# Multi-head latent attention pipeline: softmax factor diagonals, latent query and key splitting, and normaliser timing rescheduled across the Scalar, GpSimd and Vector engines

A Trainium2 kernel in raw Bass, reviewed for correctness before it was run.

## The reference

~~~python
import math
import jax, jax.numpy as jnp
from jax import lax
import numpy as np
D_MODEL = 1024
BATCH = 1
SEQ = 512
DEPTH = 2
HEAD_DIM = 64
QBLOCK = 128
N_A = 8
N_B = 8
N_B_KV = 2
WINDOW = 128
N_C = 8
N_IDX = 8
D_IDX = 32
TOPK_MAX = 256
N_D = 8
Q_LORA = 256
KV_LORA = 128
QK_NOPE = 64
QK_ROPE = 32
V_DIM = 64
ROPE_THETA = 10000.0
REL_BUCKETS = 32
REL_MAX_EXACT = 16
REL_MAX_DIST = 128
REL_SLOTS = N_B + N_C
D_FF = 4 * D_MODEL
EPS = 1e-6
EVEN_SIZES = (N_A * HEAD_DIM, N_A * HEAD_DIM, N_A * HEAD_DIM, N_A,
              N_B * HEAD_DIM, N_B_KV * HEAD_DIM, N_B_KV * HEAD_DIM)
EVEN_IN = sum(EVEN_SIZES)
EVEN_OUT = N_A * HEAD_DIM + N_B * HEAD_DIM
ODD_SIZES = (N_C * HEAD_DIM, HEAD_DIM, HEAD_DIM,
             N_IDX * D_IDX, D_IDX, N_IDX,
             Q_LORA, KV_LORA, QK_ROPE)
ODD_IN = sum(ODD_SIZES)
ODD_OUT = N_C * HEAD_DIM + N_D * V_DIM
kernel_name = "hybrid_fox_swa_dsa_mla_trunk"
def _split(h, sizes):
    outs, off = [], 0
    for s in sizes:
        outs.append(h[..., off:off + s])
        off += s
    return outs
def _rmsnorm(x, g):
    xf = x.astype(jnp.float32)
    y = xf * lax.rsqrt(jnp.mean(xf * xf, axis=-1, keepdims=True) + EPS)
    return (y * g.astype(jnp.float32)).astype(x.dtype)
def _t5_bucket(n):
    nf = n.astype(jnp.float32)
    large = REL_MAX_EXACT + (jnp.log(jnp.maximum(nf, float(REL_MAX_EXACT)) / REL_MAX_EXACT)
                             / math.log(REL_MAX_DIST / REL_MAX_EXACT)
                             * (REL_BUCKETS - REL_MAX_EXACT)).astype(jnp.int32)
    large = jnp.minimum(large, REL_BUCKETS - 1)
    return jnp.where(n < REL_MAX_EXACT, n, large)
def _rope_tables(S, dim):
    pos = jnp.arange(S, dtype=jnp.float32)
    inv = ROPE_THETA ** (-jnp.arange(0, dim, 2, dtype=jnp.float32) / dim)
    ang = pos[:, None] * inv[None, :]
    return jnp.cos(ang), jnp.sin(ang)
def _rope(x, cos, sin):
    half = x.shape[-1] // 2
    x1, x2 = x[..., :half], x[..., half:]
    c = cos[None, :, None, :].astype(x.dtype)
    s = sin[None, :, None, :].astype(x.dtype)
    return jnp.concatenate([x1 * c - x2 * s, x1 * s + x2 * c], axis=-1)
def _blocked_causal_attn(q, k, v, log_f_cum=None):
    B, S, H, dq = q.shape
    nb = S // QBLOCK
    scale = dq ** -0.5
    key_pos = jnp.arange(S)
    q_blocks = q.reshape(B, nb, QBLOCK, H, dq).transpose(1, 0, 2, 3, 4)
    starts = jnp.arange(nb) * QBLOCK
    if log_f_cum is not None:
        F_keys = log_f_cum.transpose(0, 2, 1)
        F_blocks = log_f_cum.reshape(B, nb, QBLOCK, H).transpose(1, 0, 2, 3)
        xs = (q_blocks, starts, F_blocks)
    else:
        xs = (q_blocks, starts)
    def one_block(blk):
        qb, start = blk[0], blk[1]
        logits = jnp.einsum("bqhd,bshd->bhqs", qb, k).astype(jnp.float32) * scale
        if log_f_cum is not None:
            Fq = blk[2].astype(jnp.float32).transpose(0, 2, 1)
            logits = logits + Fq[..., None] - F_keys[:, :, None, :].astype(jnp.float32)
        q_pos = start + jnp.arange(QBLOCK)
        mask = key_pos[None, :] <= q_pos[:, None]
        logits = jnp.where(mask[None, None], logits, -jnp.inf)
        p = jax.nn.softmax(logits, axis=-1)
        return jnp.einsum("bhqs,bshd->bqhd", p.astype(v.dtype), v)
    out = lax.map(one_block, xs)
    return out.transpose(1, 0, 2, 3, 4).reshape(B, S, H * v.shape[-1])
def _swa_with_sinks(q, k, v, sinks, bias_table):
    B, S, Hq, d = q.shape
    Hkv = k.shape[2]
    G = Hq // Hkv
    W = WINDOW
    nb = S // W
    qb = q.reshape(B, nb, W, Hkv, G, d)
    def band(a):
        prev = jnp.pad(a, ((0, 0), (W, 0), (0, 0), (0, 0)))[:, :S]
        return jnp.concatenate([prev.reshape(B, nb, W, Hkv, d), a.reshape(B, nb, W, Hkv, d)], axis=2)
    kb, vb = band(k), band(v)
    logits = jnp.einsum("bnqhgd,bnkhd->bnhgqk", qb, kb).astype(jnp.float32) * (d ** -0.5)
    dist = jnp.arange(W)[:, None] + W - jnp.arange(2 * W)[None, :]
    key_pos = jnp.arange(nb)[:, None] * W - W + jnp.arange(2 * W)[None, :]
    mask = ((dist >= 0) & (dist < W))[None] & (key_pos >= 0)[:, None, :]
    bias = bias_table[_t5_bucket(jnp.maximum(dist, 0))]
    bias = bias.reshape(W, 2 * W, Hkv, G).transpose(2, 3, 0, 1).astype(jnp.float32)
    logits = jnp.where(mask[None, :, None, None], logits + bias, -jnp.inf)
    sink = jnp.broadcast_to(sinks.astype(jnp.float32).reshape(Hkv, G, 1, 1), logits.shape[:-1] + (1,))
    p = jax.nn.softmax(jnp.concatenate([logits, sink], axis=-1), axis=-1)[..., :-1]
    out = jnp.einsum("bnhgqk,bnkhd->bnqhgd", p.astype(v.dtype), vb)
    return out.reshape(B, S, Hq * d)
def _dsa_sparse_attn(q, k_c, v_c, q_idx, k_idx, w_idx, bias_table, topk):
    B, S, H, d = q.shape
    nb = S // QBLOCK
    key_pos = jnp.arange(S)
    gather = jax.vmap(lambda a, i: a[i])
    xs = (q.reshape(B, nb, QBLOCK, H, d).transpose(1, 0, 2, 3, 4),
          q_idx.reshape(B, nb, QBLOCK, N_IDX, D_IDX).transpose(1, 0, 2, 3, 4),
          w_idx.reshape(B, nb, QBLOCK, N_IDX).transpose(1, 0, 2, 3),
          jnp.arange(nb) * QBLOCK)
    def one_block(blk):
        qb, qib, wib, start = blk
        q_pos = start + jnp.arange(QBLOCK)
        rel = jax.nn.relu(jnp.einsum("bqhe,bse->bqhs", qib, k_idx).astype(jnp.float32) * (D_IDX ** -0.5))
        score = jnp.einsum("bqhs,bqh->bqs", rel, wib.astype(jnp.float32) * (N_IDX ** -0.5))
        causal = key_pos[None, :] <= q_pos[:, None]
        score = jnp.where(causal[None], score, -jnp.inf)
        _, idx = lax.top_k(score, topk)
        k_sel = gather(k_c, idx)
        v_sel = gather(v_c, idx)
        logits = jnp.einsum("bqhd,bqkd->bqhk", qb, k_sel).astype(jnp.float32) * (d ** -0.5)
        dist = q_pos[None, :, None] - idx
        bias = bias_table[_t5_bucket(jnp.maximum(dist, 0))].transpose(0, 1, 3, 2).astype(jnp.float32)
        logits = jnp.where((dist >= 0)[:, :, None, :], logits + bias, -jnp.inf)
        p = jax.nn.softmax(logits, axis=-1)
        return jnp.einsum("bqhk,bqkd->bqhd", p.astype(v_c.dtype), v_sel)
    out = lax.map(one_block, xs)
    return out.transpose(1, 0, 2, 3, 4).reshape(B, S, H * d)
def _even_mixer(h, w_in, b_f, sinks, w_out, rel_bias):
    B, S, _ = h.shape
    proj = h @ w_in
    qa, ka, va, fa, qb, kb, vb = _split(proj, EVEN_SIZES)
    log_f = jax.nn.log_sigmoid((fa + b_f).astype(jnp.float32))
    F = jnp.cumsum(log_f, axis=1)
    out_a = _blocked_causal_attn(qa.reshape(B, S, N_A, HEAD_DIM), ka.reshape(B, S, N_A, HEAD_DIM),
                                 va.reshape(B, S, N_A, HEAD_DIM), F)
    out_b = _swa_with_sinks(qb.reshape(B, S, N_B, HEAD_DIM), kb.reshape(B, S, N_B_KV, HEAD_DIM),
                            vb.reshape(B, S, N_B_KV, HEAD_DIM), sinks, rel_bias[:, :N_B])
    return jnp.concatenate([out_a, out_b], axis=-1) @ w_out
def _odd_mixer(h, w_in, norm_cq, norm_ckv, w_uq, w_ukv, w_out, rel_bias, topk):
    B, S, _ = h.shape
    proj = h @ w_in
    qc, kc, vc, qi, ki, wi, cq, ckv, kr = _split(proj, ODD_SIZES)
    out_c = _dsa_sparse_attn(qc.reshape(B, S, N_C, HEAD_DIM), kc, vc,
                             qi.reshape(B, S, N_IDX, D_IDX), ki, wi, rel_bias[:, N_B:], topk)
    q_d = (_rmsnorm(cq, norm_cq) @ w_uq).reshape(B, S, N_D, QK_NOPE + QK_ROPE)
    kv_d = (_rmsnorm(ckv, norm_ckv) @ w_ukv).reshape(B, S, N_D, QK_NOPE + V_DIM)
    cos, sin = _rope_tables(S, QK_ROPE)
    q_nope, q_rope = q_d[..., :QK_NOPE], _rope(q_d[..., QK_NOPE:], cos, sin)
    k_nope, v_d = kv_d[..., :QK_NOPE], kv_d[..., QK_NOPE:]
    k_rope = jnp.broadcast_to(_rope(kr[:, :, None, :], cos, sin), (B, S, N_D, QK_ROPE))
    out_d = _blocked_causal_attn(jnp.concatenate([q_nope, q_rope], axis=-1),
                                 jnp.concatenate([k_nope, k_rope], axis=-1), v_d)
    return jnp.concatenate([out_c, out_d], axis=-1) @ w_out
def _mlp(h, w1, w2):
    return jnp.square(jax.nn.relu(h @ w1)) @ w2
def setup_inputs(seed: int = 0) -> dict:
    key = jax.random.key(seed)
    ks = jax.random.split(key, 20)
    NE = (DEPTH + 1) // 2
    NO = DEPTH // 2
    f32 = jnp.float32
    def nrm(k, shape, fan_in):
        return jax.random.normal(k, shape, f32) * (fan_in ** -0.5)
    def gain(k, shape):
        return 1.0 + 0.02 * jax.random.normal(k, shape, f32)
    return {
        "x": jax.random.normal(ks[0], (BATCH, SEQ, D_MODEL), f32),
        "norm_mix_e": gain(ks[1], (NE, D_MODEL)),
        "w_in_e": nrm(ks[2], (NE, D_MODEL, EVEN_IN), D_MODEL),
        "b_forget": 2.0 + 0.5 * jax.random.normal(ks[3], (NE, N_A), f32),
        "sink_logits": 0.5 * jax.random.normal(ks[4], (NE, N_B), f32),
        "w_out_e": nrm(ks[5], (NE, EVEN_OUT, D_MODEL), EVEN_OUT),
        "norm_mix_o": gain(ks[6], (NO, D_MODEL)),
        "w_in_o": nrm(ks[7], (NO, D_MODEL, ODD_IN), D_MODEL),
        "norm_cq": gain(ks[8], (NO, Q_LORA)),
        "norm_ckv": gain(ks[9], (NO, KV_LORA)),
        "w_uq": nrm(ks[10], (NO, Q_LORA, N_D * (QK_NOPE + QK_ROPE)), Q_LORA),
        "w_ukv": nrm(ks[11], (NO, KV_LORA, N_D * (QK_NOPE + V_DIM)), KV_LORA),
        "w_out_o": nrm(ks[12], (NO, ODD_OUT, D_MODEL), ODD_OUT),
        "norm_mlp": gain(ks[13], (DEPTH, D_MODEL)),
        "w_mlp1": nrm(ks[14], (DEPTH, D_MODEL, D_FF), D_MODEL),
        "w_mlp2": nrm(ks[15], (DEPTH, D_FF, D_MODEL), D_FF),
        "rel_bias": 0.5 * jax.random.normal(ks[16], (REL_BUCKETS, REL_SLOTS), f32),
        "norm_final": gain(ks[17], (D_MODEL,)),
    }
def reference(x, norm_mix_e, w_in_e, b_forget, sink_logits, w_out_e,
              norm_mix_o, w_in_o, norm_cq, norm_ckv, w_uq, w_ukv, w_out_o,
              norm_mlp, w_mlp1, w_mlp2, rel_bias, norm_final):
    S = x.shape[1]
    topk = min(TOPK_MAX, S // 4)
    for i in range(DEPTH):
        if i % 2 == 0:
            e = i // 2
            x = x + _even_mixer(_rmsnorm(x, norm_mix_e[e]), w_in_e[e], b_forget[e],
                                sink_logits[e], w_out_e[e], rel_bias)
        else:
            o = i // 2
            x = x + _odd_mixer(_rmsnorm(x, norm_mix_o[o]), w_in_o[o], norm_cq[o], norm_ckv[o],
                               w_uq[o], w_ukv[o], w_out_o[o], rel_bias, topk)
        x = x + _mlp(_rmsnorm(x, norm_mlp[i]), w_mlp1[i], w_mlp2[i])
    return _rmsnorm(x, norm_final)
_drawn_inputs = setup_inputs
def setup_inputs(seed=0):
    import zlib
    import numpy as np
    out = dict(_drawn_inputs(seed))
    spreads = {}
    factors = {'norm_mix_e': 4.436,
     'sink_logits': 8.0,
     'norm_mix_o': 5.97,
     'norm_cq': 8.0,
     'norm_ckv': 8.0,
     'norm_final': 2.868}
    for name, (base, spread) in spreads.items():
        noise = np.random.default_rng([zlib.crc32(name.encode()), seed]).standard_normal(out[name].shape)
        drawn = base * np.exp(spread * noise) if base else spread * noise
        out[name] = __import__('jax').numpy.asarray(drawn.astype(out[name].dtype))
    for name, factor in factors.items():
        out[name] = (out[name] * factor).astype(out[name].dtype)
    return out
~~~

## The kernel before

This version passed the check below.

Parts that the change does not touch are left out, as marked.

~~~python
from contextlib import ExitStack
import numpy as np
import concourse.bass as bass
from concourse import mybir
F32 = mybir.dt.float32
F32R = mybir.dt.float32r
BF16 = mybir.dt.bfloat16
ALU = mybir.AluOpType
ACT = mybir.ActivationFunctionType
AX = mybir.AxisListType
P = 128
D = 1024
KT = D // P
S = 512
NQ = S // P
DFF = 4 * D
GROUPS = DFF // D
EPS = 1e-6
NEG = -1e30
TAKEN = -3e38
HD = 64
NH = 8
W = 128
N_IDX, D_IDX = 8, 32
TOPK = min(256, S // 4)
ROUNDS = TOPK // 8
ROUNDS_AT = (0, 0, 0, 0, 1, 1, 2, 0, 1, 2, 2)
EARLY_ROUNDS = sum(ROUNDS_AT)
ROPE = 32
Q_LORA, KV_LORA = 256, 128
BUCKETS, MAX_EXACT, MAX_DIST = 32, 16, 128
EVEN_IN, ODD_IN = 2312, 1352
C_LEN, B_LEN = S + P - 1, 2 * W + P - 1
# ... lines 34 to 61 left out
N_CONST = 14
NORMS = ("mix_e", "mlp0", "mix_o", "cq", "ckv", "mlp1", "final")
NORM_TILES = (KT, KT, KT, 2, 1, KT, KT)
SQ_BEFORE = {k: sum(NORM_TILES[:i]) for i, k in enumerate(NORMS)}
ADD_BEFORE = {k: sum(NORM_TILES[:i]) - i for i, k in enumerate(NORMS)}
XG_BEFORE = {"mix_e": 0, "mlp0": KT, "mix_o": 2 * KT, "mlp1": 3 * KT, "final": 4 * KT}
# ... lines 68 to 74 left out
EVEN, ODD = slab_plan()
# ... lines 76 to 81 left out
N_END = N_MLP1 + 2 * KT * GROUPS
NAR = N_IN1
GAIN = {"mix_e": 0, "mlp0": 8, "mix_o": 16, "mlp1": 24, "final": 32, "cq": 40, "ckv": 42}
N_GAIN = 43
def trunk(nc, x, norm_mix_e, w_in_e, b_forget, sink_logits, w_out_e, norm_mix_o, w_in_o, norm_cq, norm_ckv,
          w_uq, w_ukv, w_out_o, norm_mlp, w_mlp1, w_mlp2, rel_bias, norm_final,
          c_onehot, c_fixed, c_rope, out):
    with ExitStack() as ctx:
        def sb(name, shape, dt=F32):
            return ctx.enter_context(nc.sbuf_tensor(name, shape, dt))
        def sem(name):
            return ctx.enter_context(nc.semaphore(name))
        bank = [ctx.enter_context(nc.psum_tensor(f"bank{i}", [P, 512], F32)) for i in range(8)]
        bias_rows = nc.dram_tensor("bias_rows", (2 * NH, 1024), F32, kind="Internal").ap()
# ... lines 96 to 133 left out
        USIZE = 19456
# ... lines 135 to 170 left out
        SC = {1: (0, 256), 2: (256, 384), 3: (640, 512)}
# ... lines 172 to 293 left out
        norms = []
        def units(j):
            if attention(j) == "B":
                return [(0, 0, 0, 130, 0), (1, 0, 130, 258, 130), (2, 1, 0, 258, 388), (3, 2, 0, 258, 646)]
            return [(0, 0, 0, 128, 0), (2, 0, 128, 384, 128), (1, 1, 0, 256, 512), (3, 2, 0, 512, 768)]
        def unit_of(j, blk):
            return [u for u in units(j) if u[0] == blk][0]
        def attention(j):
            return "ABDC"[j // NH]
        def pt_parts(j):
# ... lines 304 to 308 left out
        PT_COL = {3: 0, 4: 512, 5: 1024}
        def pt_before(j):
            return sum(len(pt_banks(i)) for i in range(j))
        def out_tile(j):
# ... lines 313 to 330 left out
        def head_steps(first, last):
            return range(first - (4 if attention(first) == "D" else 3), last)
        def latent(first, j):
            return first == 2 * NH <= j < 3 * NH
        def low_pieces():
# ... lines 336 to 347 left out
        def _(sp):
# ... lines 349 to 417 left out
            for j in range(NH, 2 * NH):
                load_strip(j)
            sp.wait_ge(pt_ready, pt_before(2 * NH))
            sp.dma_start(uq_raw, w_uq[0].rearrange("(k p) n -> p k n", p=P)).then_inc(low_loaded, 16)
            sp.dma_start(ukv_raw, w_ukv[0]).then_inc(low_loaded, 16)
# ... lines 423 to 440 left out
        def _(pe):
# ... lines 442 to 502 left out
            def scores(j):
# ... lines 504 to 517 left out
                for i, (blk, b, col, width, _) in enumerate(units(j)):
                    if i == 0 or units(j)[i - 1][1] != b:
                        if j not in (0, 2 * NH):
                            pe.wait_ge(exp_done, 3 * (j - 1) + b + 1)
                    qs = slice(P * blk, P * (blk + 1))
                    last_in_bank = i + 1 == len(units(j)) or units(j)[i + 1][1] != b
                    if kind == "B":
                        t = h // 2
# ... lines 526 to 540 left out
                    else:
# ... lines 542 to 548 left out
                        elif kind == "D":
                            product(dst, (qd[0][0:96, slot, qs], qd[1][0:96, slot, qs]),
                                    (kd[0][0:96, slot, 0:width], kd[1][0:96, slot, 0:width]), start=True, stop=False)
                            last = mm(dst[:, P * blk:P * (blk + 1)], ident_b[:, :], causal[:, :], start=False, stop=True)
# ... lines 553 to 564 left out
            def turn_probs(j):
# ... lines 566 to 568 left out
                if j == 2 * NH:
                    pe.wait_ge(slab_taken, N_OUT1)
                if attention(j) == "D":
                    pe.wait_ge(diag_made, 4 * (j % NH + 1))
                else:
                    pe.wait_ge(probs_ready, normed_before(j + 1))
                parts = pt_parts(j)
                for i, (kt, b, col, q0, nq) in enumerate(parts):
                    if (i == 0 or parts[i - 1][1] != b):
                        before = [x for x in range(j) if x // (2 * NH) == j // (2 * NH) and any(bb == b for bb, _ in pt_banks(x))]
                        if before:
                            x = before[-1]
                            k = [bb for bb, _ in pt_banks(x)].index(b)
                            pe.wait_ge(pt_lo, pt_before(x) + k + 1)
                    for q in range(q0, q0 + nq, P):
                        blk = q // P
                        _, _, _, width, pcol = unit_of(j, blk)
                        if attention(j) == "B":
                            c = pcol + (2 if kt == blk - 1 or blk == 0 else 130)
                        else:
                            c = pcol + P * kt
                        dst = bank[b][:, col + q - q0:col + q - q0 + P]
                        if attention(j) == "D":
                            done = mm(dst, probs[:, slot, c:c + P], diag[slot][:, q:q + P], start=True, stop=True)
                        else:
                            done = nc.tensor.transpose(dst, probs[:, slot, c:c + P], ident[:, :])
                    if i + 1 == len(parts) or parts[i + 1][1] != b:
                        done.then_inc(pt_ready, 1)
            def values(j):
                kind, h = attention(j), j % NH
                if j not in (0, 2 * NH):
                    pe.wait_ge(o_lo, j)
                for i, (kt, b, col, q0, nq) in enumerate(pt_parts(j)):
                    k = [bb for bb, _ in pt_banks(j)].index(b)
                    pe.wait_ge(pt_lo, pt_before(j) + k + 1)
                    pc = PT_COL[b] + col
                    t = h // 2
# ... lines 606 to 626 left out
            def latent_key(h):
# ... lines 628 to 631 left out
                product(latent_banks(h)[1][0:64, :], (wuk[0][:, HD * h:HD * (h + 1)], wuk[1][:, HD * h:HD * (h + 1)]),
                        ckv).then_inc(dq_ready, 1)
            def heads(first, last, steps):
                for s in steps:
                    if first <= s + 2 < last:
                        scores(s + 2)
                    if latent(first, s + 4):
                        latent_query((s + 4) % NH)
                    if first <= s:
                        values(s)
                    if first <= s + 1 < last:
                        turn_probs(s + 1)
                    if latent(first, s + 4):
                        latent_key((s + 4) % NH)
            def out_projection(n0, first, last):
# ... lines 647 to 649 left out
                values(last - 1)
                pe.wait_ge(pt_lo, pt_before(last))
                early = 3 if pj(n0 + 1) is not out_bank(last - 1) else 0
                if early:
# ... lines 654 to 664 left out
            for a in range(NQ):
                pe.wait_ge(x_loaded[a % 2], 16 * (a // 2 + 1))
                for half in range(2):
# ... lines 668 to 670 left out
                    for k in range(4):
                        c = P * (4 * half + k)
                        last = nc.tensor.transpose(bank[b][:, P * k:P * (k + 1)], x_tok[:, a % 2, c:c + P], ident[:, :])
                    last.then_inc(x_turned, 1)
                if a == 1:
                    nc.tensor.transpose(bank[4][:, 0:N_GAIN], g_rows, ident[0:N_GAIN, 0:N_GAIN]).then_inc(gains_turned, 1)
                    for c in range(2):
                        last = mm(bank[5 + c][0:2 * NH, :], table, onehot[:, 512 * c:512 * (c + 1)], start=True, stop=True)
                    last.then_inc(bias_made, 1)
            for n in range(N_OUT0):
# ... lines 681 to 685 left out
                if n == N_OUT0 - 1:
                    pe.wait_ge(p_lo, len(EVEN) - 4)
                    heads(0, 2 * NH, steps0[:2])
                width = NH if name == "fa" else P
                dst = pj(n)[0:NH, :] if name == "fa" else pj(n)[:, :]
# ... lines 691 to 694 left out
                if prev in ("va0", "va1", "va2", "va3", "vb"):
# ... lines 696 to 698 left out
                    turn_values(n - 1, 1 + v % 2)
            heads(0, 2 * NH, steps0[2:-1])
            out_projection(N_OUT0, 0, 16)
            mlp(N_MLP0, 0, "mlp0")
# ... lines 703 to 712 left out
            for a in range(NQ):
                last = nc.tensor.transpose(bank[3][:, 8 * a:8 * a + 8], w_scaled[:, P * a:P * (a + 1)],
                                           ident[0:8, 0:8])
            last.then_inc(wi_turned, 1)
            pe.wait_ge(p_lo, len(EVEN) + 3)
# ... lines 718 to 743 left out
            latent_values(1)
            input_slab(9, lambda: heads(2 * NH, 4 * NH, steps1[:1]), 3)
            latent_values(2)
            latent_values(3)
            input_slab(10, lambda: heads(2 * NH, 4 * NH, steps1[1:2]), 3)
            heads(2 * NH, 4 * NH, steps1[2:-1])
            out_projection(N_OUT1, 16, 32)
            mlp(N_MLP1, KT * GROUPS, "mlp1")
# ... lines 752 to 754 left out
            for a in range(NQ):
                for half in range(2):
# ... lines 757 to 759 left out
                    for k in range(4):
                        last = nc.tensor.transpose(bank[1 + i % 6][:, P * k:P * (k + 1)],
                                                   xT[:, 4 * half + k, P * a:P * (a + 1)], ident[:, :])
                    last.then_inc(fin_turned, 1)
        @block.scalar
        def _(act):
# ... lines 766 to 792 left out
            def projected(p, name, n):
                t = tbuf[:, n % 2, :]
                if name[0] == "v":
                    v = [e[0] for e in EVEN if e[0][0] == "v"].index(name)
# ... lines 797 to 840 left out
            def forget_gate(p):
                t0, s0, s1 = tbuf[0:NH, 0, :], sq[0:NH, 0, :], sq[0:NH, 1, :]
                act.wait_ge(fg_in, 1)
                nc.scalar.activation(s1, s0, ACT.Exp).then_inc(fg_out, 1)
# ... lines 845 to 867 left out
                            if m == 0:
                                act.wait_ge(low_loaded, 32)
                            src, dst = low_pieces()[m]
                            copy(dst[0], src).then_inc(low_hi, 1)
            def mlp(n0, H0, norm, following, low=False):
                root(norm)
                with act.Fori(0, GROUPS - 1) as g:
                    mlp_group(n0, H0, g)
                mlp_group(n0, H0, GROUPS - 1, following, low)
            def strip(j):
                slot = j % 2
                width = 258 if attention(j) == "B" else S
                act.wait_ge(strip_loaded[slot], 16 * strip_count(j))
                if attention(j) == "B":
                    act.wait_ge(sink_set, j % NH + 1)
                if attention(j - 2) in "BC":
                    act.wait_ge(scores_ready, 3 * (j - 1))
                copy(strip_h[:, slot, 0:width], strip_raw[:, slot, 0:width]).then_inc(strip_hi_ready, 1)
            def heads(first, last, steps):
                for s in steps:
                    if first <= s + 3 < last and attention(s + 3) in "BC":
                        strip(s + 3)
                    if first <= s:
                        for k, (b, w) in enumerate(pt_banks(s)):
                            act.wait_ge(pt_ready, pt_before(s) + k + 1)
                            if k == 0 and s:
                                act.wait_ge(o_ready, s)
                            copy(probT_h[:, PT_COL[b]:PT_COL[b] + w], bank[b][:, 0:w]).then_inc(pt_hi, 1)
                    if latent(first, s + 3):
                        h, slot = (s + 3) % NH, (s + 3) % 2
                        act.wait_ge(dq_t, h + 1)
                        copy(qd[0][0:96, slot, :], tbuf[0:96, 0, :]).then_inc(dq_hi, 1)
                        act.wait_ge(dq_taken, 2 * h + 2)
                        copy(kd[0][0:HD, slot, :], tbuf[0:HD, 1, :]).then_inc(dq_hi, 1)
                    if first == 2 * NH and 0 <= s - first < 4:
                        i = s - first
                        act.wait_ge(slab_taken, N_OUT1 - 3 + i)
                        copy(qc[0][:, i, :], qc_raw[i]).then_inc(qc_hi, 1)
                    if first <= s + 2 < last:
                        j = s + 2
                        slot = j % 2
                        if j >= 2:
                            act.wait_ge(pt_ready, pt_before(j - 1))
                        us = units(j)
                        for i, (blk, b, col, w, pc) in enumerate(us):
                            act.wait_ge(max_ready, 3 * j + b + 1)
                            e = nc.scalar.activation(probs[:, slot, pc:pc + w], bank[b][:, col:col + w], ACT.Exp,
                                                     bias=negmax[:, slot, blk:blk + 1],
                                                     accum_out=expsum[:, slot, blk:blk + 1])
                            if i + 1 == len(us) or us[i + 1][1] != b:
                                e.then_inc(exp_done, 1)
                    if first <= s:
                        tile, r = out_tile(s)
                        act.wait_ge(o_ready, s + 1)
                        copy(xh[r:r + HD, tile, :], out_bank(s)[r:r + HD, :]).then_inc(o_hi, 1)
            def out_projection(n0, norm):
                for m in range(KT):
                    n = n0 + m
                    act.wait_ge(slab_done, n + 1)
                    split_slab(n + 2)
                    square(norm, m, xT[:, m, :], (slab_taken, n + 1))
                    normed_hi(norm, m)
            act.wait_ge(consts_loaded, 16 * N_CONST)
            act.wait_ge(memsets_done, 1)
            copy(sinks[:, :, 0], sink_in[:, :])
            copy(ident_b[:, :], ident)
            copy(flip_r[:, :], rstd_k[:, 0:P])
            copy(causal[:, :], rstd_k[:, P:2 * P])
            for a in range(2):
                for half in range(2):
                    act.wait_ge(x_turned, 2 * a + half + 1)
                    copy(xT[:, 4 * half:4 * half + 4, P * a:P * (a + 1)],
                         bank[2 * (a % 2) + half][:, :].rearrange("p (k c) -> p k c", k=4)).then_inc(x_copied, 1)
            act.wait_ge(gains_turned, 1)
# ... lines 942 to 958 left out
            root("mix_e")
            steps = head_steps(0, 2 * NH)
            for n in range(N_OUT0):
                if n == N_OUT0 - 1:
                    heads(0, 2 * NH, steps[:2])
                split_slab(n + 2)
                if 0 < n <= len(EVEN) - 4:
                    projected(n - 1, EVEN[n - 1][0], n - 1)
            heads(0, 2 * NH, steps[2:3])
            for n in range(N_OUT0 - 4, N_OUT0):
                projected(n, EVEN[n][0], n)
            heads(0, 2 * NH, steps[3:])
            out_projection(N_OUT0, "mlp0")
            mlp(N_MLP0, 0, "mlp0", "mix_o", low=True)
# ... lines 973 to 996 left out
            def latent_values_hi(a):
                act.wait_ge(diag_ready, NORMS.index("ckv") + 1)
                act.wait_ge(dv_ready, a + 1)
                copy(vd[0][:, a, :], bank[1 + a % 2][:, :], fin[:, 3, a:a + 1]).then_inc(dv_hi, 1)
            steps = head_steps(2 * NH, 4 * NH)
            for i in range(4, len(ODD)):
                n = N_IN1 + i
                if i == 5:
                    projected(p0 + 4, "cq1", n - 1)
                if i == 6:
                    projected(p0 + 5, "ckv", n - 1)
                    root("cq")
                if i == 8:
                    root("ckv")
                    projected(p0 + 6, "kv", N_IN1 + 6)
                if i == 9:
                    latent_values_hi(0)
                    latent_values_hi(1)
                if i == 10:
                    heads(2 * NH, 4 * NH, steps[:2])
                    latent_values_hi(2)
                    latent_values_hi(3)
                split_slab(n + 2)
            heads(2 * NH, 4 * NH, steps[2:])
            out_projection(N_OUT1, "mlp1")
            mlp(N_MLP1, KT * GROUPS, "mlp1", "final")
            root("final")
            act.wait_ge(fin_ready, 1)
            for a in range(NQ):
                act.wait_ge(fin_turned, 2 * a + 2)
                if a >= 2:
                    act.wait_ge(out_stored[a % 2], 16)
                copy(otok[:, a % 2, 512:1024], bank[1 + (2 * a + 1) % 6][:, :], fin[:, 3, a:a + 1]).then_inc(fin_a, 1)
        @block.gpsimd
        def _(pool):
            def sub(dst, a, b):
                return nc.gpsimd.tensor_tensor(dst, a, b, ALU.subtract)
            def split(slot, n, width=P):
                pool.wait_ge(w_hi, n + 1)
                c = slice(0, KT * width)
                sub(wl[:, slot, c], raw[:, slot, c], wh[:, slot, c].bitcast(F32)).then_inc(w_lo, 1)
            def mlp(n0, groups):
                with pool.Fori(0, groups) as g:
                    for s in range(2 * KT):
                        split((n0 + s) % 2, 16 * g + (n0 + s))
            def low(m):
                src, dst = low_pieces()[m]
                pool.wait_ge(low_hi, m + 1)
                sub(dst[1], src, dst[0].bitcast(F32)).then_inc(low_lo, 1)
            def prepare(j):
                slot, h = j % 2, j % NH
                if attention(j) == "A":
                    if j == 0:
                        pool.wait_ge(p_lo, 1)
                    if j >= 2:
                        pool.wait_ge(scores_ready, 3 * (j - 1))
                    nc.gpsimd.tensor_scalar(gf[:, slot, :], gb.bitcast(F32), hot[:, h:h + 1], None, ALU.mult)\
                        .then_inc(prep_ready, 1)
                elif attention(j) in "BC":
                    width = S
                    if attention(j) == "B":
                        width = 258
                        if h >= 2:
                            pool.wait_ge(prep_ready, prep_rank(j - 2) + 1)
                        nc.gpsimd.tensor_copy(strip_raw[:, slot, 0:2], sinks[:, h, :]).then_inc(sink_set, 1)
                    pool.wait_ge(strip_hi_ready, t5_rank(j) + 1)
                    sub(strip_l[:, slot, 0:width], strip_raw[:, slot, 0:width],
                        strip_h[:, slot, 0:width].bitcast(F32)).then_inc(prep_ready, 1)
            def heads(first, last, steps):
                for s in steps:
                    if first == 2 * NH and first <= s + 1 < 3 * NH:
                        j = s + 1
                        h, slot = j % NH, j % 2
                        pool.wait_ge(dq_t, min(h + 3, NH))
                        if h >= 2:
                            pool.wait_ge(pt_ready, pt_before(j - 1))
                        pool.wait_ge(rsum_ready, j + 1)
                        for blk, _, _, _, _ in units(j):
                            nc.gpsimd.tensor_scalar(diag[slot][:, P * blk:P * (blk + 1)], ident,
                                                    rsum[:, slot, blk:blk + 1], None, ALU.mult).then_inc(diag_made, 1)
                    if first == 2 * NH and 0 <= s - first < 4:
                        i = s - first
                        pool.wait_ge(qc_hi, i + 1)
                        sub(qc[1][:, i, :], qc_raw[i], qc[0][:, i, :].bitcast(F32)).then_inc(qc_lo, 1)
                    if first <= s + 3 < last and s + 3 >= 2:
                        prepare(s + 3)
                    if latent(first, s + 3):
                        split_latent(s + 3)
                    if latent(first, s + 4):
                        rotate_latent(s + 4)
            def rotate_latent(j):
                h = j % NH
                if h:
                    pool.wait_ge(dq_lo, 2 * h)
                else:
                    pool.wait_ge(w_lo, N_OUT1)
                pool.wait_ge(dq_taken, 2 * h + 1)
                nc.gpsimd.tensor_tensor(tbuf[64:96, 0, :], tbuf[64:96, 0, :], sq[64:96, 0, :], ALU.add).then_inc(dq_t, 1)
            def split_latent(j):
                h, slot = j % NH, j % 2
                pool.wait_ge(dq_hi, 2 * h + 1)
                pool.wait_ge(dq_t, h + 1)
                sub(qd[1][0:96, slot, :], tbuf[0:96, 0, :], qd[0][0:96, slot, :].bitcast(F32)).then_inc(dq_lo, 1)
                pool.wait_ge(dq_hi, 2 * h + 2)
                sub(kd[1][0:HD, slot, :], tbuf[0:HD, 1, :], kd[0][0:HD, slot, :].bitcast(F32)).then_inc(dq_lo, 1)
            for n in range(N_OUT0 + 2):
                if n in (N_OUT0 - 4, N_OUT0 - 3):
                    prepare(n - (N_OUT0 - 4))
                split(n % 2, n, NH if n == 0 else P)
            heads(0, 2 * NH, head_steps(0, 2 * NH))
            for n in range(N_OUT0 + 2, N_MLP0):
                split(n % 2, n)
            mlp(N_MLP0, GROUPS - 1)
            for n in range(N_IN1 - 2 * KT, N_IN1 + 6):
                split(n % 2, n)
                m = n - (N_IN1 - KT) - 2
                if 0 <= m < KT:
                    low(m)
            pool.wait_ge(idx_added, 3 * N_IDX)
            for blk in (1, 2, 3):
                c0 = SC[blk][0] + P * blk
                last = nc.gpsimd.affine_select(out=score[:, c0:c0 + P], in_=score[:, c0:c0 + P], compare_op=ALU.is_ge,
                                               fill=NEG, base=0, pattern=[[-1, P]], channel_multiplier=1)
            last.then_inc(causal_cut, 1)
            steps = head_steps(2 * NH, 4 * NH)
            for n in range(N_IN1 + 6, N_OUT1 + 2):
                split(n % 2, n)
                if n == N_OUT1 - 1:
                    heads(2 * NH, 4 * NH, steps[:1])
                    pool.wait_ge(dq_t, 1)
                if n == N_OUT1:
                    heads(2 * NH, 4 * NH, steps[1:2])
                    pool.wait_ge(dq_t, 2)
            heads(2 * NH, 4 * NH, steps[2:])
            for n in range(N_OUT1 + 2, N_MLP1):
                split(n % 2, n)
            mlp(N_MLP1, GROUPS)
        @block.vector
        def _(dve):
            v = nc.vector
            own = Steps(dve, step_v)
            def f(ap):
                return ap.bitcast(F32)
            def sub(dst, a, b):
                return v.tensor_tensor(dst, a, f(b), ALU.subtract)
            def token_factors(norm, sums):
                width = {"cq": Q_LORA, "ckv": KV_LORA}.get(norm, D)
                ms, b, y = fin[:, 0, :], fin[:, 1, :], fin[:, 2, :]
                i = NORMS.index(norm) + 1
                dve.wait_ge(sum_ready, i)
                own.link(v.tensor_scalar(ms, sums, 1.0 / width, EPS, ALU.mult, ALU.add))
                v.reciprocal(b, ms).then_inc(rec_ready, 1)
                dve.wait_ge(root_ready, i)
# ... lines 1150 to 1152 left out
            def spread_factors(norm):
                token_factors(norm, bank[0][:, 0:NQ])
                for a in range(NQ):
                    last = v.tensor_scalar(sq[:, 0, P * a:P * (a + 1)], ident, fin[:, 3, a:a + 1], None, ALU.mult)
                last.then_inc(diag_ready, 1)
            def take_factors(norm, dst, factor=None):
# ... lines 1159 to 1168 left out
            def take_slab(n, scale=1.0, dst=None):
                dve.wait_ge(slab_done, n + 1)
                rank = n if n < N_OUT0 else len(EVEN) + n - N_IN1
                if rank >= 3 and dst is None:
                    dve.wait_ge(p_lo, rank - 1)
                v.scalar_tensor_tensor(tbuf[:, n % 2, :] if dst is None else dst, pj(n)[:, :], scale, rstd[:, :], ALU.mult, ALU.mult)\
                    .then_inc(slab_taken, 1)
            def add_squares(norm, m):
# ... lines 1177 to 1180 left out
            def normed_lo(norm, m):
                T = XG_BEFORE[norm] + m
# ... lines 1183 to 1186 left out
            def projected(p, name, n):
                t = tbuf[:, n % 2, :]
                dve.wait_ge(p_hi, p + 1)
                if name == "fa":
# ... lines 1191 to 1233 left out
            def forget_gate():
                t0, t1, s0, s1, q0 = tbuf[0:NH, 0, :], tbuf[0:NH, 1, :], sq[0:NH, 0, :], sq[0:NH, 1, :], rstd_q[0:NH, :]
                dve.wait_ge(slab_done, 1)
                own.link(v.tensor_tensor(t0, pj(0)[0:NH, :], rstd[0:NH, :], ALU.mult))
                v.tensor_scalar(t0, t0, bfor[:, :], None, ALU.add).then_inc(slab_taken, 1)
                dve.wait_ge(slab_taken, 1)
                v.scalar_tensor_tensor(s0, t0, -1.0, t0, ALU.mult, ALU.min).then_inc(fg_in, 1)
                dve.wait_ge(fg_out, 1)
                own.link(v.tensor_scalar(s0, s1, 1.0, None, ALU.add))
# ... lines 1243 to 1248 left out
                own.link(v.tensor_tensor(s1, s1, t1, ALU.subtract))
                own.link(v.scalar_tensor_tensor(t0, t0, 0.0, s1, ALU.min, ALU.subtract))
                v.tensor_tensor_scan(q0, s0, t0, 0.0, ALU.mult, ALU.add).then_inc(fg_in, 1)
                dve.wait_ge(fg_in, 3)
            def mlp_group(n0, H0, g, norm=None):
                for s in range(2 * KT):
# ... lines 1255 to 1257 left out
                    if s < KT:
                        H = 8 * g + (H0 + s)
                        t, h = tbuf[:, s % 2, :], sq[:, s % 2, :]
                        v.tensor_tensor(t, ps, rstd[:, :], ALU.mult).then_inc(slab_taken, 1)
                        dve.wait_ge(slab_taken, n + 1)
# ... lines 1263 to 1287 left out
            def maxima(j):
                if j >= 2:
                    dve.wait_ge(exp_done, 3 * (j - 1))
                us = units(j)
                for i, (blk, b, col, w, _) in enumerate(us):
                    dve.wait_ge(scores_ready, 3 * j + b + 1)
                    m = v.reduce_max(negmax[:, j % 2, blk:blk + 1], bank[b][:, col:col + w], AX.X, negate=True)
                    if i + 1 == len(us) or us[i + 1][1] != b:
                        m.then_inc(max_ready, 1)
            def sums(j):
                dve.wait_ge(exp_done, 3 * (j + 1))
                if j >= 2:
                    if attention(j - 2) == "D":
                        dve.wait_ge(diag_made, 4 * ((j - 2) % NH + 1))
                    else:
                        dve.wait_ge(probs_ready, normed_before(j - 1))
                v.reciprocal(rsum[:, j % 2, :], expsum[:, j % 2, :]).then_inc(rsum_ready, 1)
            def normalise(j):
                sums(j)
                dve.wait_ge(rsum_ready, j + 1)
                for blk, _, _, w, pc in units(j):
                    pr = probs[:, j % 2, pc:pc + w]
                    v.tensor_scalar(pr, pr, rsum[:, j % 2, blk:blk + 1], None, ALU.mult).then_inc(probs_ready, 1)
            def outputs_lo(j):
                tile, r = out_tile(j)
                dve.wait_ge(o_hi, j + 1)
                sub(xl[r:r + HD, tile, :], out_bank(j)[r:r + HD, :], xh[r:r + HD, tile, :]).then_inc(o_lo, 1)
            def heads(first, last, steps):
                for s in steps:
                    if first <= s + 1 < last and attention(s + 1) == "D":
                        sums(s + 1)
                    if first <= s:
                        for k, (b, w) in enumerate(pt_banks(s)):
                            dve.wait_ge(pt_hi, pt_before(s) + k + 1)
                            c = slice(PT_COL[b], PT_COL[b] + w)
                            sub(probT_l[:, c], bank[b][:, 0:w], probT_h[:, c]).then_inc(pt_lo, 1)
                    if first <= s + 2 < last:
                        maxima(s + 2)
                    if first <= s + 1 < last and attention(s + 1) != "D":
                        normalise(s + 1)
                    if latent(first, s + 4):
                        take_latent_query(s + 4)
                    if first <= s:
                        outputs_lo(s)
                    if latent(first, s + 4):
                        take_latent_key(s + 4)
                    if first == 2 * NH and 0 <= s + 2 - first < ROUNDS - EARLY_ROUNDS:
                        top8()
                    if first == 2 * NH and s + 2 - first == ROUNDS - EARLY_ROUNDS:
                        v.tensor_scalar(mask_c[:, :], score[:, :], 0.5 * TAKEN, NEG, ALU.is_gt, ALU.mult)\
                            .then_inc(mask_ready, 1)
            def take_latent_query(j):
                h = j % NH
                scale = float((HD + ROPE) ** -0.5)
                if h:
                    dve.wait_ge(dq_lo, 2 * h - 1)
                dve.wait_ge(dq_ready, 2 * h + 1)
                v.scalar_tensor_tensor(tbuf[0:96, 0, :], latent_banks(h)[0][0:96, :], scale, rstd_q[0:96, :], ALU.mult, ALU.mult)
                v.scalar_tensor_tensor(sq[64:96, 0, :], latent_banks(h)[0][96:128, :], scale, rstd_q[96:128, :],
                                       ALU.mult, ALU.mult).then_inc(dq_taken, 1)
            def take_latent_key(j):
                h = j % NH
                if h:
                    dve.wait_ge(dq_lo, 2 * h)
                dve.wait_ge(dq_ready, 2 * h + 2)
                v.tensor_tensor(tbuf[0:HD, 1, :], latent_banks(h)[1][0:HD, :], rstd_k[0:HD, :], ALU.mult).then_inc(dq_taken, 1)
            def top8():
                for blk in (1, 2, 3):
                    c0, w = SC[blk]
# ... lines 1357 to 1385 left out
            projected(len(EVEN) - 5, "vb", len(EVEN) - 5)
            steps = head_steps(0, 2 * NH)
            dve.wait_ge(spread_done, 1)
            dve.wait_ge(bias_stored, 16)
            for i in range(4):
                if i == 3:
                    heads(0, 2 * NH, steps[:2])
                take_slab(N_OUT0 - 4 + i, HD ** -0.5, qb_raw[i])
            heads(0, 2 * NH, steps[2:3])
            for n in range(N_OUT0 - 4, N_OUT0):
                projected(n, EVEN[n][0], n)
            heads(0, 2 * NH, steps[3:])
            out_projection(N_OUT0, "mlp0")
            mlp(N_MLP0, 0, "mlp0", "mix_o")
# ... lines 1400 to 1402 left out
            dve.wait_ge(slab_taken, N_IN1 + 1)
            rotate(tbuf[:, N_IN1 % 2, :], kr32).then_inc(kr_rotated, 1)
            for i in (1, 2):
                take_slab(N_IN1 + i)
# ... lines 1407 to 1431 left out
            def latent_values_lo(a):
                dve.wait_ge(dv_hi, a + 1)
                v.scalar_tensor_tensor(vd[1][:, a, :], bank[1 + a % 2][:, :], fin[:, 3, a:a + 1], f(vd[0][:, a, :]),
                                       ALU.mult, ALU.subtract).then_inc(dv_lo, 1)
            steps = head_steps(2 * NH, 4 * NH)
            for i in range(4, len(ODD)):
                n = N_IN1 + i
                if i >= 9:
                    heads(2 * NH, 4 * NH, steps[i - 9:i - 8])
                if i < 7:
                    take_slab(n)
# ... lines 1443 to 1461 left out
                for _ in range(ROUNDS_AT[i]):
                    top8()
            heads(2 * NH, 4 * NH, steps[2:])
            out_projection(N_OUT1, "mlp1")
            mlp(N_MLP1, KT * GROUPS, "mlp1", "final")
# ... lines 1467 to 1474 left out
_INS = ["x", "norm_mix_e", "w_in_e", "b_forget", "sink_logits", "w_out_e", "norm_mix_o", "w_in_o", "norm_cq",
        "norm_ckv", "w_uq", "w_ukv", "w_out_o", "norm_mlp", "w_mlp1", "w_mlp2", "rel_bias", "norm_final"]
def kernel(**inputs):
# ... lines 1478 to 1483 left out
    for name, a in given.items():
        arrays[f"in_{name}"] = a
        args.append(nc.dram_tensor(f"in_{name}", a.shape, mybir.dt.from_np(a.dtype), kind="ExternalInput").ap())
    out = nc.dram_tensor("out", (1, S, D), F32, kind="ExternalOutput").ap()
# ... lines 1488 to 1491 left out
~~~

## The change

The diagonal matrices that scale the D heads' probabilities during the transpose matmul move from GpSimd to ScalarE, as copies of `ident` scaled by `rsum`. The latent query's high and low parts are now made one step earlier, in the same step as its rotation, while the key's parts stay one step later. VectorE computes a head's reciprocal sums as soon as that head's exponentials exist, before it waits for the step's output. Together these changes should shorten GpSimd's chain and have each D head's operands ready before TensorE needs them.

~~~diff
--- before.py
+++ after.py
@@ -882,22 +882,29 @@
                     act.wait_ge(sink_set, j % NH + 1)
                 if attention(j - 2) in "BC":
                     act.wait_ge(scores_ready, 3 * (j - 1))
                 copy(strip_h[:, slot, 0:width], strip_raw[:, slot, 0:width]).then_inc(strip_hi_ready, 1)
+            def factors_of_sums(j):
+                h, slot = j % NH, j % 2
+                if h >= 2:
+                    act.wait_ge(pt_ready, pt_before(j - 1))
+                act.wait_ge(rsum_ready, j + 1)
+                for blk, _, _, _, _ in units(j):
+                    copy(diag[slot][:, P * blk:P * (blk + 1)], ident, rsum[:, slot, blk:blk + 1]).then_inc(diag_made, 1)
             def heads(first, last, steps):
                 for s in steps:
                     if first <= s + 3 < last and attention(s + 3) in "BC":
                         strip(s + 3)
+                    if latent(first, s + 1):
+                        factors_of_sums(s + 1)
                     if first <= s:
                         for k, (b, w) in enumerate(pt_banks(s)):
                             act.wait_ge(pt_ready, pt_before(s) + k + 1)
                             if k == 0 and s:
                                 act.wait_ge(o_ready, s)
                             copy(probT_h[:, PT_COL[b]:PT_COL[b] + w], bank[b][:, 0:w]).then_inc(pt_hi, 1)
                     if latent(first, s + 3):
                         h, slot = (s + 3) % NH, (s + 3) % 2
-                        act.wait_ge(dq_t, h + 1)
-                        copy(qd[0][0:96, slot, :], tbuf[0:96, 0, :]).then_inc(dq_hi, 1)
                         act.wait_ge(dq_taken, 2 * h + 2)
                         copy(kd[0][0:HD, slot, :], tbuf[0:HD, 1, :]).then_inc(dq_hi, 1)
                     if first == 2 * NH and 0 <= s - first < 4:
                         i = s - first
@@ -919,8 +926,12 @@
                     if first <= s:
                         tile, r = out_tile(s)
                         act.wait_ge(o_ready, s + 1)
                         copy(xh[r:r + HD, tile, :], out_bank(s)[r:r + HD, :]).then_inc(o_hi, 1)
+                    if latent(first, s + 4):
+                        h, slot = (s + 4) % NH, (s + 4) % 2
+                        act.wait_ge(dq_t, h + 1)
+                        copy(qd[0][0:96, slot, :], tbuf[0:96, 0, :]).then_inc(dq_hi, 1)
             def out_projection(n0, norm):
                 for m in range(KT):
                     n = n0 + m
                     act.wait_ge(slab_done, n + 1)
@@ -1011,12 +1022,13 @@
                     projected(p0 + 6, "kv", N_IN1 + 6)
                 if i == 9:
                     latent_values_hi(0)
                     latent_values_hi(1)
+                    heads(2 * NH, 4 * NH, steps[:1])
                 if i == 10:
-                    heads(2 * NH, 4 * NH, steps[:2])
                     latent_values_hi(2)
                     latent_values_hi(3)
+                    heads(2 * NH, 4 * NH, steps[1:2])
                 split_slab(n + 2)
             heads(2 * NH, 4 * NH, steps[2:])
             out_projection(N_OUT1, "mlp1")
             mlp(N_MLP1, KT * GROUPS, "mlp1", "final")
@@ -1063,41 +1075,34 @@
                     sub(strip_l[:, slot, 0:width], strip_raw[:, slot, 0:width],
                         strip_h[:, slot, 0:width].bitcast(F32)).then_inc(prep_ready, 1)
             def heads(first, last, steps):
                 for s in steps:
-                    if first == 2 * NH and first <= s + 1 < 3 * NH:
-                        j = s + 1
-                        h, slot = j % NH, j % 2
-                        pool.wait_ge(dq_t, min(h + 3, NH))
-                        if h >= 2:
-                            pool.wait_ge(pt_ready, pt_before(j - 1))
-                        pool.wait_ge(rsum_ready, j + 1)
-                        for blk, _, _, _, _ in units(j):
-                            nc.gpsimd.tensor_scalar(diag[slot][:, P * blk:P * (blk + 1)], ident,
-                                                    rsum[:, slot, blk:blk + 1], None, ALU.mult).then_inc(diag_made, 1)
                     if first == 2 * NH and 0 <= s - first < 4:
                         i = s - first
                         pool.wait_ge(qc_hi, i + 1)
                         sub(qc[1][:, i, :], qc_raw[i], qc[0][:, i, :].bitcast(F32)).then_inc(qc_lo, 1)
                     if first <= s + 3 < last and s + 3 >= 2:
                         prepare(s + 3)
                     if latent(first, s + 3):
-                        split_latent(s + 3)
+                        split_key(s + 3)
                     if latent(first, s + 4):
-                        rotate_latent(s + 4)
-            def rotate_latent(j):
+                        rotate_query(s + 4)
+                        split_query(s + 4)
+            def rotate_query(j):
                 h = j % NH
                 if h:
                     pool.wait_ge(dq_lo, 2 * h)
                 else:
                     pool.wait_ge(w_lo, N_OUT1)
                 pool.wait_ge(dq_taken, 2 * h + 1)
                 nc.gpsimd.tensor_tensor(tbuf[64:96, 0, :], tbuf[64:96, 0, :], sq[64:96, 0, :], ALU.add).then_inc(dq_t, 1)
-            def split_latent(j):
+            def split_query(j):
                 h, slot = j % NH, j % 2
                 pool.wait_ge(dq_hi, 2 * h + 1)
                 pool.wait_ge(dq_t, h + 1)
                 sub(qd[1][0:96, slot, :], tbuf[0:96, 0, :], qd[0][0:96, slot, :].bitcast(F32)).then_inc(dq_lo, 1)
+            def split_key(j):
+                h, slot = j % NH, j % 2
                 pool.wait_ge(dq_hi, 2 * h + 2)
                 sub(kd[1][0:HD, slot, :], tbuf[0:HD, 1, :], kd[0][0:HD, slot, :].bitcast(F32)).then_inc(dq_lo, 1)
             for n in range(N_OUT0 + 2):
                 if n in (N_OUT0 - 4, N_OUT0 - 3):
@@ -1122,12 +1127,10 @@
             for n in range(N_IN1 + 6, N_OUT1 + 2):
                 split(n % 2, n)
                 if n == N_OUT1 - 1:
                     heads(2 * NH, 4 * NH, steps[:1])
-                    pool.wait_ge(dq_t, 1)
                 if n == N_OUT1:
                     heads(2 * NH, 4 * NH, steps[1:2])
-                    pool.wait_ge(dq_t, 2)
             heads(2 * NH, 4 * NH, steps[2:])
             for n in range(N_OUT1 + 2, N_MLP1):
                 split(n % 2, n)
             mlp(N_MLP1, GROUPS)
@@ -1313,10 +1316,8 @@
                 dve.wait_ge(o_hi, j + 1)
                 sub(xl[r:r + HD, tile, :], out_bank(j)[r:r + HD, :], xh[r:r + HD, tile, :]).then_inc(o_lo, 1)
             def heads(first, last, steps):
                 for s in steps:
-                    if first <= s + 1 < last and attention(s + 1) == "D":
-                        sums(s + 1)
                     if first <= s:
                         for k, (b, w) in enumerate(pt_banks(s)):
                             dve.wait_ge(pt_hi, pt_before(s) + k + 1)
                             c = slice(PT_COL[b], PT_COL[b] + w)
@@ -1326,14 +1327,16 @@
                     if first <= s + 1 < last and attention(s + 1) != "D":
                         normalise(s + 1)
                     if latent(first, s + 4):
                         take_latent_query(s + 4)
+                    if first == 2 * NH and 0 <= s + 2 - first < ROUNDS - EARLY_ROUNDS:
+                        top8()
+                    if latent(first, s + 2):
+                        sums(s + 2)
                     if first <= s:
                         outputs_lo(s)
                     if latent(first, s + 4):
                         take_latent_key(s + 4)
-                    if first == 2 * NH and 0 <= s + 2 - first < ROUNDS - EARLY_ROUNDS:
-                        top8()
                     if first == 2 * NH and s + 2 - first == ROUNDS - EARLY_ROUNDS:
                         v.tensor_scalar(mask_c[:, :], score[:, :], 0.5 * TAKEN, NEG, ALU.is_gt, ALU.mult)\
                             .then_inc(mask_ready, 1)
             def take_latent_query(j):
~~~

## The check

The check is the build for the chip, then a run in the instruction-level simulator with its race detector on. The run must end, and the outputs must be finite and agree with the reference within bounds. The ways it can end:

A. it passes
B. a data race: two accesses to the same memory (SBUF, PSUM or DRAM) that nothing orders, a PSUM bank conflict among them
C. a semaphore race: a wait that different increments can meet, or an increment or clear that is not ordered with a wait and can change what the wait sees
D. deadlock or hang: instructions wait on each other for ever, whether the build finds the cycle, the simulator stops, or the run times out
E. NaN or inf turns up in an output or on the way
F. wrong values: finite, but they differ from the reference by more than the check allows
G. a read of memory that was never written or still holds another tile's data, or an access out of bounds
H. the build refuses the kernel: no space, an operand or instruction that the hardware rules do not allow, or a check of the builder such as low-precision accumulation
I. the chip stops the program with an error

## The review, before the run

Step numbers: the second attention phase runs s = 12..31 and the D heads are j = 16..23, with h = j − 16.

**Counts**
- `dq_hi`: ACT emits qd(0) at s=12, then kd(0), qd(1) at s=13, and so on. qd(h) still gives 2h+1 and kd(h) gives 2h+2.
- `dq_lo`: Pool emits `split_query(0)`, then `split_key(0)`, `split_query(1)`, and so on, with the same numbering. VectorE's waits on 2h−1 and 2h and Pool's own wait on 2h keep their meaning.
- `diag_made`: four units per head, now only from ACT at s=15..22. `turn_probs(j)` still waits for 4(h+1), and `sums(j)`, from j = 18 on, for 4(h−1).
- `rsum_ready`: `sums(16..23)` run at s=14..21 and `normalise(24)` at s=23, so the order is kept.

**Reuse of `qd`.** This is the sharpest data hazard. At step s ACT writes qd for j=s+4 into the slot that `scores(s+2)` reads in that same step. The copy comes after the exponentials of s+2. Those waited on `max_ready` for all three banks, and `maxima` waited on `scores_ready`, so TensorE has finished reading. Pool's low half waits on `dq_hi`, so it is covered too. kd still follows the exponentials of s+1.

**`tbuf`, `sq`.** VectorE rewrites the query rows after `dq_lo >= 2h-1`. That follows ACT's read (`dq_hi`) and the rotation (`dq_t`). Key rows wait for `dq_lo >= 2h`. Both are safe.

**`diag`, `rsum`, `expsum`.** ACT waits `pt_ready >= pt_before(j-1)` before reusing a diag slot and `rsum_ready >= j+1` before reading factors. `sums(j)` waits for the diagonals of j−2. `probs` reaches TensorE through `exp_done`, `rsum_ready` and `diag_made`. The old Pool wait on `dq_t >= min(h+3, NH)` is matched, because ACT's preceding step waited for the same value before its qd copy.

**Removed Pool waits.** `pool.wait_ge(dq_t, 1)` and `pool.wait_ge(dq_t, 2)` are subsumed by `pool.wait_ge(dq_t, h + 1)` in `split_query`. The Trainium skill's GPSIMD page asks for a semaphore wait when one Pool instruction reads what a different core wrote in the previous one. The rotation still has one on both sides.

**Deadlock, steady state.**
- ACT's first action in step s needs `sums(s+1)`, which VectorE ran in step s−1.
- `sums(s+2)` needs ACT's exponentials of step s. These need `maxima(s+2)`, earlier in the same VectorE step, and transposes from TensorE step s−1.
- ACT's trailing qd copy needs Pool's rotation. That needs this step's kd copy, already issued, and `take_latent_query(s+4)`, which precedes `top8` and `sums`.
- Nothing waits on its own later work.

**Deadlock, start-up.**
- At i=9 ACT waits for `dq_t` 1. This needs `split(N_OUT1-1)`, whose high part was made at i=8, and `latent_query(0)` inside slab 9. Neither needs `split_slab(N_OUT1)`, which now follows.
- At i=10 ACT waits for `dv_ready` 3 and 4 before step 13. TensorE issues those products before slab 10. VectorE's step 13 already needed `latent_query(1)`, which comes after them, so the earlier passing version shows they depend only on prior VectorE work.
- Pool's `split(N_OUT1)` follows ACT's i=9 slab split.

**Numerics and legality.** `copy` with a `[P, 1]` scale is already used with `fin`. An identity times a reciprocal gives the same values as before. `top8` still runs seven times at s=14..20, before the mask at s=21.

**Least trust.** The first qd writes move earlier: slot 0 from i=10 to i=9, and slot 1 to before slab 10 ends. If qd shared storage with a buffer dying in that window, it would race. The layout is not shown. The inputs that slab 9 reads cannot overlap slot 0, which could already be written before slab 10, reading the same inputs, finished. The waits inside `latent_query` and `latent_key` are also not shown, but they are unchanged.

A 0.85, B 0.05, C 0.02, D 0.04, E 0.005, F 0.015, G 0.005, H 0.01, I 0.005

Forecast: A

## The result

The version passed the check.

## An earlier try

An earlier version of this change deadlocked:

~~~text
DeadlockException: Deadlock detected!
simulate(): machine quiescent with 19 timeline(s) still parked — deadlock:
  core 0 I-3691: parked on SemWait { wait: SyncWait { sync_type: semaphore, id: 169, ant_name: Some("dv_lo"), wait_mode: sem_ge_imm, wait_value: Some(4), wait_reg: None }, receive_overhead_ns: 12 }
  core 0 I-369: parked on SemWait { wait: SyncWait { sync_type: semaphore, id: 113, ant_name: Some("w_hi"), wait_mode: sem_ge_imm, wait_value: Some(104), wait_reg: None }, receive_overhead_ns: 0 }
  core 0 I-6776: parked on SemWait { wait: SyncWait { sync_type: semaphore, id: 172, ant_name: Some("dq_t"), wait_mode: sem_ge_imm, wait_value: Some(2), wait_reg: None }, receive_overhead_ns: 8 }
  core 0 I-6778: parked on DeviceAcquire { device: Engine { engine: Activation, component: WAIT_STAGE }, role: OTHER, parts: DeviceParts { mask: 65535, mode: 0 } }
  core 0 I-7754: parked on SemWait { wait: SyncWait { sync_type: semaphore, id: 171, ant_name: Some("dq_taken"), wait_mode: sem_ge_imm, wait_value: Some(3), wait_reg: None }, receive_overhead_ns: 35 }
[cut]
~~~

From that version to this one:

~~~diff
--- before.py
+++ after.py
@@ -1019,21 +1019,21 @@
                     root("cq")
                 if i == 8:
                     root("ckv")
                     projected(p0 + 6, "kv", N_IN1 + 6)
                 if i == 9:
                     latent_values_hi(0)
                     latent_values_hi(1)
                     heads(2 * NH, 4 * NH, steps[:1])
                 if i == 10:
-                    heads(2 * NH, 4 * NH, steps[1:2])
                     latent_values_hi(2)
                     latent_values_hi(3)
+                    heads(2 * NH, 4 * NH, steps[1:2])
                 split_slab(n + 2)
             heads(2 * NH, 4 * NH, steps[2:])
             out_projection(N_OUT1, "mlp1")
             mlp(N_MLP1, KT * GROUPS, "mlp1", "final")
             root("final")
             act.wait_ge(fin_ready, 1)
             for a in range(NQ):
                 act.wait_ge(fin_turned, 2 * a + 2)
                 if a >= 2:
~~~

## Which parts matter

Each of these was run through the same check:

- the change without its part at lines 886 to 890 (from `def heads(first, last, steps):`) of the kernel before: deadlocked ("DeadlockException: Deadlock detected! / simulate(): machine quiescent with 46 timeline(s) still parked — deadlock: /   core 0 I-372: parked on SemWait { wait: SyncWait { sync_type: semaphore, id: 143, ant_name: Some("qc_lo"), wait_mode: sem_ge_imm, wait_value: Some(4), wait_reg: None }, receive_overhead_ns: 0 }")
- the change without its part at lines 898 to 923 (from `act.wait_ge(dq_t, h + 1)`) of the kernel before: passed the check
- the change without its part at lines 1015 to 1076 (from `if i == 10:`) of the kernel before: deadlocked ("DeadlockException: Deadlock detected! / simulate(): machine quiescent with 19 timeline(s) still parked — deadlock: /   core 0 I-3691: parked on SemWait { wait: SyncWait { sync_type: semaphore, id: 169, ant_name: Some("dv_lo"), wait_mode: sem_ge_imm, wait_value: Some(4), wait_reg: None }, receive_overhead_ns: 12 }")

## Why

**The start-up order decides.** The earlier try differs from this version only in the place of one line of ScalarE's `i == 10` branch, the call of step 13, and it deadlocked. The code order on each side of that cycle is as follows.

- In the earlier try, ScalarE ran step 13 (`steps[1:2]`) first. That step ends with `act.wait_ge(dq_t, h + 1)` for head 17, where h = 1, so it needs `dq_t` 2. `latent_values_hi(2)` and `latent_values_hi(3)` came after it.
- GpSimd's step 13 runs `rotate_query(17)`, whose second wait is `dq_taken` 2·1+1 = 3. The increment to `dq_t` 2 follows it.
- VectorE's increment to `dq_taken` 3 is in `take_latent_query(17)`, behind a wait for `dq_ready` 3.
- TensorE produces that product, `latent_query(1)`, in its own step 13 inside slab 10, after `latent_values(2)` and `latent_values(3)`.
- VectorE's `latent_values_lo(3)` brings `dv_lo` to 4 and needs `dv_hi` 4. ScalarE gives `dv_hi` 4 only in `latent_values_hi(3)`.

The message shows three matching waits: `dv_lo` 4, `dq_t` 2 and `dq_taken` 3. Among the printed waits an odd `dq_taken` target fits only GpSimd's rotation, so the `dq_t` 2 wait, two instruction numbers before one held at the Activation wait stage, is taken as ScalarE's.

Read with that order, ScalarE waits for GpSimd, and GpSimd for VectorE's query. TensorE is held too: it waits for `dv_lo` 4, which needs ScalarE's later lines. That the `dv_lo` 4 wait belongs to TensorE is inferred, because those lines are left out. VectorE's own parked wait is cut from the message, and its calls of `latent_values_lo` are left out too; if they stand ahead of its step 13, it stops there on `dv_hi` and the cycle closes without TensorE.

Putting `latent_values_hi(2)` and `(3)` first breaks the cycle. The kernel before tolerated the old order because its step 13 copied `qd` for `s + 3`, head 16, and so needed only `dq_t` 1.

The run without the part at lines 1015 to 1076 restores the old order. It deadlocks with 19 parked timelines and the same `dv_lo` 4 line. That part also holds the removal of GpSimd's diagonals, so that removal is not tested alone.

**The diagonals have one producer.** `turn_probs` waits for `pe.wait_ge(diag_made, 4 * (j % NH + 1))`. Without `factors_of_sums` and its call nothing increments `diag_made`, and that run deadlocked with 46 parked timelines. The printed line, `qc_lo` 4, is consistent. GpSimd gives the fourth `qc_lo` at s = 19, while TensorE's first D transposes belong to its step 15.

**The `qd` slot.** ScalarE's new copy for `s + 4` writes the slot that `scores(s + 2)` reads. It stands after the exponentials of `s + 2`. Their wait on `max_ready` follows `maxima`, which waits on `scores_ready`.

The run without this move (lines 898 to 923) also passed. The earlier copy is therefore not needed for correctness.

**Slips close by, not run.**
- The trailing `qd` copy ahead of the `kd` copy in a step would close a cycle. `rotate_query(s+4)` waits for `dq_lo` 2h, from `split_key(s+3)`, which needs the `dq_hi` 2h that the `kd` copy gives.
- `sums(s + 2)` ahead of `maxima(s + 2)` would wait for exponentials that need those maxima.

**Not settled.** No run isolates step 12's place at `i == 9`, the new place of `sums` on VectorE, or the removed waits `pool.wait_ge(dq_t, 1)` and `pool.wait_ge(dq_t, 2)`. The storage layout of `qd` and `diag` is left out; for it only the pass with the race detector speaks.

## On a chip

The pass shows no timing, so whether moving the diagonals to ScalarE helps is open. The Trainium skill's page "ScalarE: Activation LUTs" gives about 93 ns extra for each [128,1] pointer operand, and the code issues four such copies per D head. No chip run of this version is shown.

## The review in hindsight

The forecast was right, and the deciding step was the start-up check: "At i=10 ACT waits for `dv_ready` 3 and 4 before step 13. TensorE issues those products before slab 10." The earlier try shows that this order separates a pass from a deadlock.

The support offered there had a gap. The review wrote that "the earlier passing version shows they depend only on prior VectorE work", but the moved waiter is ScalarE. The kernel before ran ScalarE's step 13 ahead of `latent_values_hi(2)`, so its pass could not show that the products were independent of that step. TensorE's printed order, with `latent_values(2)` and `(3)` before `input_slab(10, ...)`, which the review also gave, was the better argument.

The review gave least trust to the storage of `qd`. The runs point to the branch at `i == 10` as the fragile place. Its remark that the old `dq_t` wait "is matched" was also not needed. In the passing run without the `qd` move, ScalarE had waited for one less before `factors_of_sums` (`dq_t` s−13 against s−12), and nothing raced.

## What to carry to other kernels

When a copy moves one step earlier in a software pipeline, recompute the semaphore value that each prologue step now needs. Then check what stands behind that wait in the same engine's order: here one step of lead turned `dq_t` 1 into `dq_t` 2, and the old prologue order deadlocked. When a producer moves between engines, count that its semaphore still gets the increments its waits expect, since a run without the new source hung. A hoist that passes both with and without its own part was not needed for correctness in that check; when judging whether it is safe, check at least the slot's last reader.
